# A change to a kernel

A Trainium2 kernel in Tile. Each change is traced through the code before it is run; then its result is given, and at the end why.

## The inputs

From the reference program:

~~~python
D_MODEL = 1024
BATCH = 1
SEQ = 1024
DEPTH = 1
DEC_BATCH = 1
DEC_SEQ = 32
PAST_LEN = 512
CHUNK = 64
N_META = 16
Q_BLOCK = 128
SB_HEADS = 8
SB_HEAD_DIM = 64
SB_WIDTH = SB_HEADS * SB_HEAD_DIM
HG_HEADS = 4
HG_HEAD_DIM = 128
HG_WIDTH = HG_HEADS * HG_HEAD_DIM
D_FF = 2816
EPS = 1e-6
IN_SPLITS = [SB_WIDTH, SB_WIDTH, SB_WIDTH, HG_WIDTH, HG_WIDTH, HG_WIDTH, HG_WIDTH, D_MODEL, D_MODEL]
N_IN = sum(IN_SPLITS)
kernel_name = 'streaming_stickbreak_hgrn2_macaron'
_drawn_inputs = setup_inputs
def setup_inputs(seed: int = 0) -> dict:
    key = jax.random.key(seed)
    ks = jax.random.split(key, 32)
    nrm = lambda k, s, sc: jax.random.normal(k, s, jnp.float32) * sc
    gain = lambda k, s: 1.0 + 0.02 * jax.random.normal(k, s, jnp.float32)
    L_cache = N_META + PAST_LEN
    return {
        'x_prompt': nrm(ks[0], (BATCH, SEQ, D_MODEL), 1.0),
        'x_sample': nrm(ks[1], (DEC_BATCH, DEC_SEQ, D_MODEL), 1.0),
        'cache_sb_k': nrm(ks[2], (DEPTH, DEC_BATCH, L_cache, SB_HEADS, SB_HEAD_DIM), 1.0),
        'cache_sb_v': nrm(ks[3], (DEPTH, DEC_BATCH, L_cache, SB_HEADS, SB_HEAD_DIM), 1.0),
        'state_hgrn': nrm(ks[4], (DEPTH, DEC_BATCH, HG_HEADS, HG_HEAD_DIM, HG_HEAD_DIM), 0.5),
        'meta_tokens': nrm(ks[5], (N_META, D_MODEL), 1.0),
        'ffn1_norm': gain(ks[6], (DEPTH, D_MODEL)),
        'ffn1_w_gate': nrm(ks[7], (DEPTH, D_MODEL, D_FF), D_MODEL ** -0.5),
        'ffn1_w_up': nrm(ks[8], (DEPTH, D_MODEL, D_FF), D_MODEL ** -0.5),
        'ffn1_w_down': nrm(ks[9], (DEPTH, D_FF, D_MODEL), D_FF ** -0.5),
        'mix_norm': gain(ks[10], (DEPTH, D_MODEL)),
        'w_in': nrm(ks[11], (DEPTH, D_MODEL, N_IN), D_MODEL ** -0.5),
        'b_gate': nrm(ks[12], (DEPTH, 2 * D_MODEL), 0.02),
        'hg_lb_logits': nrm(ks[13], (DEPTH + 1, HG_WIDTH), 0.1),
        'hg_out_norm': gain(ks[14], (DEPTH, HG_WIDTH)),
        'w_branch_a': nrm(ks[15], (DEPTH, SB_WIDTH, D_MODEL), SB_WIDTH ** -0.5),
        'w_branch_b': nrm(ks[16], (DEPTH, HG_WIDTH, D_MODEL), HG_WIDTH ** -0.5),
        'w_out': nrm(ks[17], (DEPTH, D_MODEL, D_MODEL), D_MODEL ** -0.5),
        'ffn2_norm': gain(ks[18], (DEPTH, D_MODEL)),
        'ffn2_w_gate': nrm(ks[19], (DEPTH, D_MODEL, D_FF), D_MODEL ** -0.5),
        'ffn2_w_up': nrm(ks[20], (DEPTH, D_MODEL, D_FF), D_MODEL ** -0.5),
        'ffn2_w_down': nrm(ks[21], (DEPTH, D_FF, D_MODEL), D_FF ** -0.5),
        'final_norm': gain(ks[22], (D_MODEL,)),
    }
def setup_inputs(seed=0):
    import zlib
    import numpy as np
    out = dict(_drawn_inputs(seed))
    spreads = {}
    factors = {'ffn1_norm': 5.47,
     'b_gate': 22.554,
     'hg_out_norm': 64.0,
     'ffn2_norm': 8.0,
     'final_norm': 7.965,
     'cache_sb_k': 8.0,
     'cache_sb_v': 6.738}
    for name, (base, spread) in spreads.items():
        noise = np.random.default_rng([zlib.crc32(name.encode()), seed]).standard_normal(out[name].shape)
        drawn = base * np.exp(spread * noise) if base else spread * noise
        out[name] = __import__('jax').numpy.asarray(drawn.astype(out[name].dtype))
    for name, factor in factors.items():
        out[name] = (out[name] * factor).astype(out[name].dtype)
    return out
~~~

## The kernel

This version passes the check below. Parts that the changes do not touch are left out, as marked.

~~~python
from contextlib import ExitStack
import numpy as np
import concourse.bass as bass
import concourse.tile as tile
from concourse import mybir
from concourse._compat import with_exitstack
F32 = mybir.dt.float32
F32R = mybir.dt.float32r
BF16 = mybir.dt.bfloat16
AF = mybir.ActivationFunctionType
ALU = mybir.AluOpType
AX = mybir.AxisListType
P = 128
D = 1024
KC = D // P
N_META = 16
SEQ = 1024
NS = 32
T = N_META + SEQ + NS
SAMP0 = N_META + SEQ
TT = ((0, 400), (400, 384), (784, 288))
TD = ((16, 384), (400, 384), (784, 288))
TW = 400
# ... lines 24 to 28 left out
D_FF = 2816
FC = D_FF // P
# ... lines 31 to 39 left out
GW = 384
LEVELS = (64, 32, 16, 8, 4, 2, 1)
NF = len(LEVELS) - 1
def _constants():
    ident = np.eye(P, dtype=np.float32)
    ones = np.ones((P, P), np.float32)
# ... lines 46 to 50 left out
    for L in LEVELS[2:]:
        same = (s[:, None] // (2 * L)) == (s[None, :] // (2 * L))
        left = (s[:, None] // L) % 2 == 0
        right = (s[None, :] // L) % 2 == 1
        masks.append((same & left & right).astype(np.float32))
    masks.append(np.eye(BL, dtype=np.float32))
    masks = np.tile(np.stack(masks, 1).reshape(BL, NF * BL), (4, 1))
    return np.ascontiguousarray(
        np.concatenate([ident, ones, causal, sample, masks], 1))
C_ID, C_ON, C_CA, C_SM, C_HG, C_END = 0, 128, 256, 384, 416, 416 + NF * BL
BANKS = {"mm": 2, "z": 4, "tr": 1, "o": 1}
def rev(ap):
    last = ap.ap[-1]
    return bass.AP(ap.tensor, ap.offset + (last[1] - 1) * last[0],
                   [list(x) for x in ap.ap[:-1]] + [[-last[0], last[1]]])
@with_exitstack
def tile_encoder_step(ctx, tc, x_prompt, x_sample, cache_k, cache_v, state_hgrn, meta_tokens,
# ... lines 68 to 72 left out
    V, A, G = nc.vector, nc.scalar, nc.gpsimd
    class InOrder:
        on, last = False, None
        def queue(self, made):
            if self.on:
                if self.last is not None:
                    tc.add_manual_dep(made.ins, self.last.name, order, reason="order")
                self.last = made.ins
            return made
        def matmul(self, *args, **more):
            return self.queue(nc.tensor.matmul(*args, **more))
        def transpose(self, *args, **more):
            return self.queue(nc.tensor.transpose(*args, **more))
    PE = InOrder()
# ... lines 87 to 93 left out
    def act(out, in_, func, **more):
        i = A.activation(out, in_, func, **more).ins
        tc.add_manual_dep(i, table["set"].name, order, reason="table")
        table["used"].append(i)
    base = ctx.enter_context(tc.tile_pool(name="base", bufs=1))
    wp = ctx.enter_context(tc.tile_pool(name="wp", bufs=3))
    banks = {}
    def psum(kind):
        if "pool" in banks:
            banks.pop("pool").__exit__(None, None, None)
        if kind is not None:
# ... lines 105 to 113 left out
        return banks["of"].tile([P, 512], F32, tag=tag, name=f"ps_{tag}", bufs=BANKS[tag])
    def two_banks(tag):
        return banks["of"].tile([P, 2, 512], F32, tag=tag, name=tag, bufs=2 if tag == "pu" else 1)
# ... lines 117 to 123 left out
    ones = cst[:, C_ON:C_ON + P]
    gains = base.tile([P, 3, KC], F32, name="gains")
# ... lines 126 to 133 left out
    class Wide:
        def __init__(self, tag, dt):
            self.tiles = [base.tile([P, KC, max(n, SLOTS[j] * QW // 2)], dt, tag=f"{tag}{j}", name=f"{tag}{j}")
                          for j, (_, n) in enumerate(TT)]
        def __getitem__(self, key):
            p, k, s = key
            for tile_, (t0, n) in zip(self.tiles, TT):
# ... lines 141 to 144 left out
    def weights(parts, own=None):
        raw = wp.tile([P, D], F32, tag="raw", name="raw", bufs=2)
# ... lines 147 to 156 left out
        if own is None:
            hi = wp.tile([P, D], F32R, tag="whi", name="whi")
# ... lines 159 to 162 left out
        V.tensor_tensor(lo, raw, hi.bitcast(F32), op=ALU.subtract)
        return hi, lo
    mark = [None]
    def products(ps, n, terms):
        last = len(terms) - 1
        for j, (wh, wl, xh, xl) in enumerate(terms):
            PE.matmul(ps[:, :n], wh, xh, start=(j == 0), stop=False)
            PE.matmul(ps[:, :n], wh, xl, start=False, stop=False)
            mark[0] = PE.matmul(ps[:, :n], wl, xh, start=False, stop=(j == last)).ins
    def ktile(w, k):
        return w[:, k * P:(k + 1) * P]
    def split(dst_h, dst_l, src):
        A.activation(dst_h, src, AF.Copy)
        V.tensor_tensor(dst_l, src, dst_h.bitcast(F32), op=ALU.subtract)
    width = [TW]
    homes = {"junk": ("ms", 1), "diag": ("ys", 1)}
# ... lines 179 to 206 stand in the diff
            waiting.pop(0)()
    def scale_rows(pool, ps, R, t0, n, eng=G):
        s = slice(t0, t0 + n)
        ms = pool.tile([P, width[0]], F32, tag="ms", name="ms", bufs=1)[:, :n]
        y = pool.tile([P, width[0]], F32, tag="ys", name="ys", bufs=1)[:, :n]
        A.activation(ms, ps[:, :n], AF.Identity, scale=1.0 / D, bias=epsb)
        act(y, ms, AF.Ln)
        act(y, y, AF.Exp, scale=-0.5)
        eng.tensor_tensor(ms, ms, y, op=ALU.mult)
        eng.tensor_tensor(ms, ms, y, op=ALU.mult)
        eng.tensor_scalar(ms, ms, -0.5, 1.5, op0=ALU.mult, op1=ALU.add)
        eng.tensor_tensor(R[:, s], y, ms, op=ALU.mult)
    def chunks(acc, t0, n):
        return [acc[:, k, t0:t0 + n] for k in range(KC)]
# ... lines 221 to 224 left out
    x1_dram = dram.tile([P, KC, T], F32, name="x1_dram")
    gate_dram = dram.tile([16, P, T], F32, name="gate_dram")
    x0_dram = dram.tile([P, KC, T], F32, name="x0_dram")
    x2_dram = dram.tile([P, KC, T], F32, name="x2_dram")
    mid_dram = [dram.tile([FC // 2, P, 2, 7, 2, qw], F32, name=f"mid{j}_dram") for j, qw in enumerate((QW, QW2))]
# ... lines 230 to 240 left out
    def slots(tag, j, dt, n=None, qw=QW):
        n = SLOTS[j] if n is None else n
        return base.tile([P, n, 4, qw], dt, tag=f"{tag}{j}", name=f"{tag}{j}s")
    def product(ps, w, x, first):
        wh, wl = w
        xh, xl = x
        n = xh.shape[-1]
        for k in range(4):
            for j, (a, b) in enumerate(((wh, xh), (wh, xl), (wl, xh))):
                mark[0] = PE.matmul(ps[:, :n], ktile(a, k), b[:, k, :], start=(first and k == 0 and j == 0),
                                    stop=(k == 3 and j == 2), skip_group_check=True).ins
    class Seven:
        def __init__(self, pool, t0, qw, w_gate, w_up, mids, tags, homes):
            self.pool, self.t0, self.qw, self.w_gate, self.w_up, self.tags = pool, t0, qw, w_gate, w_up, tags
# ... lines 255 to 261 stand in the diff
        def where(self, g, th, b):
            c = self.t0 + (2 * b + th) * self.qw
            return g[:, c:c + self.qw]
        def send(self, i, gs):
            def part(c, th):
                return gs[c][:, self.t0:].rearrange("p (b t n) -> p b t n", b=2, t=2)[:, :, th]
            def away(name, v, left=None, right=None):
                def work():
                    if left is not None:
                        V.tensor_tensor(v, left, right, op=ALU.subtract)
                    at = self.stages.pop(0) if i == FC // 2 - 1 else ("R", "st")[len(self.later) % 2]
                    shape = [P, 2, 2, self.qw]
                    if at == "R":
# ... lines 275 to 280 stand in the diff
                    nc.gpsimd.dma_start(self.mids[i, :, :, NAMES.index(name)], st.bitcast(F32))
                self.later.append(work)
            b11, b12, b21, b22 = (part(c, th) for c in range(2) for th in range(2))
            away("B11", b11)
            away("T1", b11, b12, b11)
            away("B21", b21)
            away("T3", b12, b22, b12)
# ... lines 288 to 296 stand in the diff
        def plain(self, c, before=lambda q: None, after=lambda q: None):
            qw, where = self.qw, self.where
            gw = self.ahead.pop(c) if c in self.ahead else self.block(self.w_gate, c)
            uw = self.block(self.w_up, c)
            g = self.tile("g", [P, T])
            for q in range(4):
                before(q)
                b, th = divmod(q, 2)
                pss = []
                for wh, wl in (gw, uw):
                    ps = bank(rotate=True)
                    for kh in range(2):
                        ks = slice(kh * 512, (kh + 1) * 512)
                        product(ps, (wh[:, ks], wl[:, ks]), self.B[kh, th, b], kh == 0)
                    pss.append(ps)
                after(q)
                silu(where(g, th, b), pss[0][:, :qw])
                V.tensor_tensor(where(g, th, b), pss[1][:, :qw], where(g, th, b), op=ALU.mult)
            self.gs.append(g)
# ... lines 316 to 320 left out
            h = wp.tile([P, D], F32R, tag="whi", name="whi")
# ... lines 322 to 324 left out
        def unit(self, w, i, gs, gate):
            qw, where, hilo, X = self.qw, self.where, self.hilo, self.X
            raws = []
            for x in range(2):
                raw = self.tile("raw2", [P, D]) if x else wp.tile([P, D], F32, tag="raw", name="raw", bufs=2)
                c = 2 * i + x
                nc.sync.dma_start(raw.rearrange("p (k m) -> p k m", k=KC),
                                  w[0][:, c * P:(c + 1) * P].rearrange("(k p) m -> p k m", p=P))
                raws.append(raw)
# ... lines 334 to 337 left out
            V.tensor_tensor(s1, a21, a22, op=ALU.add)
# ... lines 339 to 345 left out
            def out(c, th, b, part, ps):
                to = where(gs[c], th, b)
                if gate:
                    if part is not None:
                        V.tensor_tensor(to, part, ps[:, :qw], op=ALU.add)
                    silu(to, ps[:, :qw] if part is None else to)
                else:
                    if part is not None:
                        V.tensor_tensor(part, part, ps[:, :qw], op=ALU.add)
                    V.tensor_tensor(to, ps[:, :qw] if part is None else part, to, op=ALU.mult)
            parts = [self.tile("s", [P, 4, qw]) for b in range(2)]
            x, y, z = {}, {}, {}
            def first(b):
                x[b] = bank(rotate=True)
                product(x[b], A11, X["B11", b], True)
                A.activation(parts[b][:, 0], x[b][:, :qw], AF.Copy)
# ... lines 362 to 365 left out
            def third(b):
                product(x[b], S2, X["T2", b], False)
                A.activation(parts[b][:, 1], x[b][:, :qw], AF.Copy)
            def fourth(b):
                y[b] = bank(rotate=True)
                product(y[b], S1, X["T1", b], True)
                A.activation(parts[b][:, 2], y[b][:, :qw], AF.Copy)
# ... lines 373 to 377 left out
                out(0, 1, b, parts[b][:, 1], y[b])
            def seventh(b):
                product(x[b], A22, X["T4", b], False)
                out(1, 0, b, None, x[b])
            steps = first, second, third, fourth, fifth, sixth, seventh
            if i == FC // 2 - 1 and not gate:
                for b in range(2):
                    for step in steps:
                        step(b)
            else:
# ... lines 388 to 394 stand in the diff
                self.unit(self.w_gate, i, gs, True)
                self.unit(self.w_up, i, gs, False)
                while self.later:
                    self.later.pop(0)()
                self.send(i, gs)
        class Home:
            def __init__(self, ff, i):
                self.ff, self.i, self.at = ff, i, {}
            def load(self, b):
                ff, j = self.ff, self.i % 3
                tag, n = ((("xh0", 6), ("xh1", 6)), (("xl0", 6), ("xl1", 6)), (("xh2", 4), ("xl2", 4)))[j][b]
                t = base.tile([P, n, 2, ff.qw], F32R, tag=tag, name=f"u_{tag}")
                nc.sync.dma_start(t.bitcast(F32), ff.mids[self.i, :, b, 0:n])
                for x in range(n):
                    self.at[NAMES[x], b] = t[:, x]
            def load_rest(self):
                ff, j = self.ff, self.i % 3
                x = 6 if j < 2 else 4
                for tag, bufs in ff.homes[j]:
                    t = ff.pool.tile([P, 2, 2, ff.qw], F32R, tag=tag, name=f"u_{tag}", bufs=bufs)
                    nc.sync.dma_start(t.bitcast(F32), ff.mids[self.i, :, :, x])
                    for b in range(2):
                        self.at[NAMES[x], b] = t[:, b]
# ... lines 418 to 424 left out
        def lanes(self, w, which, own=None):
            raw = wp.tile([P, D], F32, tag="raw", name="raw", bufs=2)
# ... lines 427 to 443 left out
            V.tensor_tensor(s[:, 2], a21, a22, op=ALU.add)
# ... lines 445 to 450 left out
                sh = wp.tile([P, 4, 2, P], F32R, tag="whi", name="whi")
# ... lines 452 to 456 left out
        def down(self, w, resid, final, after, early):
            qw, last = self.qw, FC // 2 - 1
            accs = [slots("acc", j, F32, None, qw) for j in range(3)]
            self.acc = acc = [accs[m // 3][:, m % 3] for m in range(KC)]
            begun = set()
            class Job:
                def __init__(job, units, mp, b=None):
                    job.units, job.mp, job.b, job.done = units, mp, b, None
                def tile(job, tag):
                    return two_banks(tag) if job.b is None else bank("o" if tag == "pf" else "z")
                def at(job, ps):
                    return ps[:, :, :qw] if job.b is None else ps[:, :qw]
                def product(job, ps, a, x, first):
                    for b in range(2) if job.b is None else (job.b,):
                        to = ps[:, b, :qw] if job.b is None else ps[:, :qw]
                        for u, (unit, W, lane) in enumerate(job.units):
                            (wh, wl), v = W[a], unit.at[x, b]
                            for j, (p, q) in enumerate(((wh, 0), (wh, 1), (wl, 0))):
                                mark[0] = PE.matmul(to, p[:, lane], v[:, q], start=(first and u == 0 and j == 0),
                                                    stop=(u == len(job.units) - 1 and j == 2),
                                                    skip_group_check=True).ins
                def out(job, mh, th, ps):
                    m = 2 * job.mp + mh
                    if job.b is None:
# ... lines 481 to 483 left out
                    if (m, th, job.b) in begun or (m, th, None) in begun or (m, th, 0) in begun and job.b is None:
                        V.scalar_tensor_tensor(to, job.at(ps), 0.5, to, op0=ALU.mult, op1=ALU.add)
                    else:
                        begun.add((m, th, job.b))
                        A.activation(to, job.at(ps), AF.Copy, scale=0.5)
                def p1(job):
# ... lines 490 to 492 left out
                    A.activation(job.at(job.u), job.at(job.v), AF.Copy)
# ... lines 494 to 501 left out
                    job.product(job.u, "S2", "T2", False)
                    job.out(1, 0, job.u)
                def p5(job):
                    job.product(job.f, "A22", "T4", False)
                    job.out(1, 0, job.f)
                def p6(job):
                    job.product(job.u, "S1", "T1", False)
                    job.out(1, 1, job.u)
                def p7(job):
# ... lines 511 to 521 stand in the diff
                    step(job.p1)
                    if before:
                        step(before.p6)
                    step(job.p2)
                    step(job.p4 if job.done == "end" else job.p3)
                    if before:
# ... lines 528 to 533 stand in the diff
                    step(job.p5)
                    before = job
                if before.done != "end":
                    before.p6()
                before.p7()
                while queue:
                    queue.pop(0)()
            units = {}
            def add_residual(m):
                r = self.tile("s", [P, 4, qw])
                nc.sync.dma_start(r.rearrange("p q n -> p (q n)"), resid[:, m, self.t0:])
                V.tensor_tensor(acc[m], acc[m], r, op=ALU.add)
            def sends(n):
                for _ in range(n):
                    self.later.pop(0)()
# ... lines 549 to 554 stand in the diff
            sends(4)
# ... lines 556 to 562 stand in the diff
                for s in range(1, last + 1):
                    for mp in ((0, 1) if s % 2 else (2, 3)):
                        if s == last - 1 and mp == 1 or s == last and mp == 3:
                            continue
                        if mp % 2 == 0 and s < last:
                            units[s + 1] = self.home(s + 1)
                        W = ahead if s == 1 and mp == 0 else self.lanes(w, ((s - 1, mp), (s, mp)))
# ... lines 570 to 576 stand in the diff
            W3 = self.lanes(w, ((last - 1, 3), (last, 3)))
            W1 = self.lanes(w, ((last - 2, 1), (last - 1, 1)))
            W01 = self.lanes(w, ((last, 0), (last, 1)), ("raw2", "s"))
            functions(final)
            if early:
                early()
            jobs = []
            for b in range(2):
                u8, u9, u10 = (units[last - 2 + x] for x in range(3))
                jobs += [Job([(u9, W3, 0), (u10, W3, 1)], 3, b), Job([(u10, W01, 0)], 0, b),
                         Job([(u8, W1, 0), (u9, W1, 1), (u10, W01, 1)], 1, b)]
            jobs[2].done, jobs[5].done = lambda: after(0), "end"
            run(jobs)
            for work in after(1):
                work()
            PE.on, PE.last = False, None
    with tc.tile_pool(name="f1", bufs=2) as pool:
        ff = Seven(pool, 0, QW, ffn1_w_gate, ffn1_w_up, mid_dram[0],
                   dict(g=("g", 4), s=("s", 2), S=("S", 2), raw2=("raw2", 2)),
                   ((("xe2", 1),), (("xe3", 1),), (("xe0", 1), ("xe1", 1), ("st", 1))))
        B, X = ff.B, ff.X
        def f32s(tag, bufs=2):
# ... lines 599 to 609 left out
        G.memset(odds, 0.0)
        rows = []
        for q in range(4):
            for h in range(2):
# ... lines 614 to 616 left out
                rows.append(xt)
# ... lines 618 to 622 left out
        R = base.tile([P, T], F32, tag="R", name="R")
        functions("silu_and_others")
        def scales(tiles):
# ... lines 626 to 628 left out
            for j, xt in enumerate(tiles):
                for h in range(2):
                    junk = temp(pool, "junk")
                    A.activation(junk.bitcast(BF16)[:, :512], xt[:, h * 512:(h + 1) * 512], AF.Square,
                                 accum_out=ss[:, h, j:j + 1])
            ms, y, r1 = ss[:, 0, :m], ss[:, 1, :m], ss[:, 2, :m]
            V.tensor_tensor(ms, ms, y, op=ALU.add)
            V.tensor_scalar(ms, ms, 1.0 / D, EPS, op0=ALU.mult, op1=ALU.add)
            G.tensor_tensor(y, ms, half[:, :m], op=ALU.pow)
            V.tensor_tensor(r1, y, y, op=ALU.mult)
            V.tensor_tensor(ms, ms, r1, op=ALU.mult)
            V.tensor_scalar(ms, ms, -0.5, 1.5, op0=ALU.mult, op1=ALU.add)
            V.tensor_tensor(r1, y, ms, op=ALU.mult)
            return [r1[:, j:j + 1] for j in range(m)]
        def spread(q, r1, odd):
            diag = temp(pool, "diag")
            ps = bank(rotate=True)
            for h in range(2):
                c = slice(h * P, (h + 1) * P)
                G.tensor_scalar(diag[:, c], ident, r1[h], None, op0=ALU.mult)
                PE.matmul(ps[:, c], ones, diag[:, c], start=True, stop=True)
            p, c = slice(32 * q, 32 * q + ODD), slice(2 * P, QW)
            G.tensor_scalar(diag[p, c], ident[p, p], odd[p], None, op0=ALU.mult)
            PE.matmul(ps[:, c], ones[p], diag[p, c], start=True, stop=True)
            A.activation(R[:, q * QW:(q + 1) * QW], ps[:, :QW], AF.Copy)
        hi, lo = ([slots(tag, j, F32R) for j in range(3)] for tag in ("xh", "xl"))
# ... lines 655 to 658 left out
        last = [extra(j, F32) for j in range(2)]
        def value(kh, th, b):
            return last[b] if (kh, th) == (1, 0) else plain[b][:, {(0, 0): 0, (0, 1): 1, (1, 1): 2}[kh, th]]
        def columns(q):
            b, th = divmod(q, 2)
            for kh in range(2):
                x0 = f32s("s")
                v = value(kh, th, b)
                for k in range(4):
# ... lines 668 to 674 left out
                    V.scalar_tensor_tensor(v[:, k], ps[:, :QW], gains[:, 0, 4 * kh + k:4 * kh + k + 1],
                                           R[:, q * QW:(q + 1) * QW], op0=ALU.mult, op1=ALU.mult)
# ... lines 677 to 703 left out
        def columns_ahead(q):
            if q == 0:
                r = scales(rows[0:2] + [odds])
                found.append(r[2])
# ... lines 708 to 717 left out
        for b in range(2):
            X["T4", b] = B[0, 1, b]
            split(*X["T4", b], t4s[b])
            X["B11", b], X["B21", b], X["B22", b] = B[0, 0, b], B[1, 0, b], B[1, 1, b]
        ff.rest()
        fed = {}
        homes.update(sq=("S", 2))
        def early1():
            fed["w"] = weights([(w_in[0][:, COL_ZF:COL_ZF + P], KC)])
        def after1(b):
# ... lines 728 to 740 stand in the diff
        xh, xl, R = xh1, xl1, R1
        def project(col, evac, tiles=TT):
            project_all([(col, evac)], tiles)
        def project_all(units, tiles=TT, rotate=False, between=None, ahead=()):
            ws = list(ahead) + [weights([(w_in[0][:, col:col + P], KC)]) for col, _ in units[len(ahead):]]
            pending = []
            for t0, n in tiles:
                for (wh, wl), (_, evac) in zip(ws, units):
                    ps = bank("mm", rotate=rotate)
                    products(ps, n, [(ktile(wh, k), ktile(wl, k), xh[:, k, t0:t0 + n], xl[:, k, t0:t0 + n])
# ... lines 751 to 761 stand in the diff
        def zf_unit(h):
            def evac(ps, t0, n):
                z = oab[:, h, t0:t0 + n]
                V.tensor_tensor(z, ps[:, :n], R[:, t0:t0 + n], op=ALU.mult)
                raw_gates.append(z)
                if not waiting:
                    if table["name"] != "sigmoid_and_others":
                        functions("sigmoid_and_others")
                    while raw_gates:
                        z = raw_gates.pop(0)
# ... lines 772 to 778 stand in the diff
        project_all([gate_spec(pool, j) for j in js], TD)
    def gate_unit(pool, j):
        gate_units(pool, [j])
    def gate_spec(pool, j):
        def evac(ps, t0, n):
            st = pool.tile([P, GW], F32, tag="gst", name="gst", bufs=2)
            V.tensor_tensor(st[:, :n], ps[:, :n], R[:, t0:t0 + n], op=ALU.mult)
            nc.sync.dma_start(gate_dram[j, :, t0:t0 + n], st[:, :n])
        return COL_GA + j * P, evac
    units = list(range(16))
    fill = (1, 0, 1, 1, 0, 1, 1, 0, 1, 1, 1, 0)
    with tc.tile_pool(name="hg", bufs=1) as pool:
        def g_unit(h):
            def evac(ps, t0, n):
                st = pool.tile([P, GW], F32, tag="gst", name="gst", bufs=2)
                sg = oab[:, 4 + h, t0:t0 + n]
                V.tensor_tensor(sg, ps[:, :n], R[:, t0:t0 + n], op=ALU.mult)
                act(st[:, :n], sg, AF.Sigmoid)
                V.scalar_tensor_tensor(sg, sg, hgn[:, h:h + 1], st[:, :n], op0=ALU.mult, op1=ALU.mult)
            return COL_G + h * P, evac
        project_all([zf_unit(3)], TT, True)
        for h in range(HG):
            project_all([g_unit(h)], TD, True)
# ... lines 802 to 808 left out
        V.tensor_tensor(lsum, lg[:, 0, :], lg[:, 1, :], op=ALU.add)
# ... lines 810 to 813 left out
        V.tensor_tensor(lb, lg[:, 0, :], lg[:, 1, :], op=ALU.add)
        V.tensor_tensor(lb, lb, lg[:, 0, :], op=ALU.subtract)
        omlb = base.tile([P, HG], F32, name="omlb")
        V.tensor_scalar(omlb, lb, -1.0, 1.0, op0=ALU.mult, op1=ALU.add)
        scs = [pool.tile([P, P], F32, name=f"sc{j}") for j in range(2)]
        for t in scs:
            G.memset(t, 0.0)
        heads = {}
        def head_units(h):
            qs, ivs, ims = heads.setdefault(h, ([], [], []))
            def evac_q(ps, t0, n):
                q = pool.tile([P, GW], F32, tag="q", name="q", bufs=4)
                V.tensor_tensor(q[:, :n], ps[:, :n], R[:, t0:t0 + n], op=ALU.mult)
                qs.append(q)
            project(COL_QH + h * P, evac_q, TD)
            def evac_i(ps, t0, n):
                ih = pool.tile([P, TW], F32, tag="ih", name="ih", bufs=2)
                V.tensor_tensor(ih[:, :n], ps[:, :n], R[:, t0:t0 + n], op=ALU.mult)
                def rows():
# ... lines 833 to 841 left out
                    ivs.append(iv)
                    if n != GW:
                        im = pool.tile([NS, P], F32, tag="im", name="im", bufs=3)
                        A.activation(im[:w], pt[:w, 3 * P:], AF.Copy)
                        ims.append(im)
                return rows
            project(COL_IH + h * P, evac_i)
        def decays(f, kg, q, r0, wr, wf):
# ... lines 850 to 859 left out
            ms = [m]
            prod, x = f[:, r0:r0 + wr], 0
            by_block = {}
            for L in (1, 2, 4, 8, 16, 32):
# ... lines 864 to 884 left out
                ms.append(m)
# ... lines 886 to 898 left out
            last = None
# ... lines 900 to 903 left out
            if wr > wf:
# ... lines 905 to 910 left out
                last = by_block[32][:, wf // 32:wf // 32 + 1]
            return ms[::-1], qe, kd, (total, last)
        behind_meta = pool.tile([P, N_META + 1], F32, name="behind_meta")
        G.memset(behind_meta[:, N_META:], 1.0)
        head_units(0)
        for h in range(HG):
            qs, ivs, ims = heads.pop(h)
            S = None
            for g, (t0, n) in enumerate(TT):
# ... lines 920 to 926 left out
                V.tensor_scalar(f[:, :n], oab[:, h, t0:t0 + n], omlb[:, h:h + 1], lb[:, h:h + 1],
                                op0=ALU.mult, op1=ALU.add)
                kg = pool.tile([P, TW], F32, tag="kg", name="kg", bufs=2)
                V.tensor_scalar(kg[:, :n], f[:, :n], -1.0, 1.0, op0=ALU.mult, op1=ALU.add)
                wf = npr * P
                ms, qe, kd, total = decays(f, kg, q, r0, wr, wf)
# ... lines 933 to 943 left out
                def scores(pp, c, blocks):
                    for l in range(NF):
                        for i in range(blocks):
                            x = c + i * BL
                            fine = l < NF - 1
                            left = ms[l + 2][:, x:x + BL] if fine else kg[:, r0 + x:r0 + x + BL]
                            right = ms[l + 2][:, x:x + BL] if fine else q[:, x:x + BL]
# ... lines 951 to 956 left out
                    V.tensor_reduce(sd[:rows], pm[:rows].rearrange("p (l t) -> p t l", l=NF), axis=AX.X, op=ALU.add)
                    return sd
                def chunk(j):
                    c = j * P
                    pp = bank("z")
                    PE.matmul(pp[0:64, 0:64], ms[0][:, c:c + 64], ms[0][:, c + 64:c + P], start=True, stop=True)
                    for x in (0, 64):
                        PE.matmul(pp[x:x + BL, 64:96], ms[1][:, c + x:c + x + BL], ms[1][:, c + x + BL:c + x + 64],
                                  start=True, stop=True)
                    sd = scores(pp, c, 4)
                    sc = scs.pop(0)
                    scs.append(sc)
# ... lines 969 to 971 left out
                    for i in range(4):
                        rows = slice(i * BL, (i + 1) * BL)
                        (G if i < 2 else V).tensor_copy(sc[rows, rows], sd[rows])
# ... lines 975 to 988 left out
                for j in range(npr):
                    c = j * P
                    if j >= 1 and j + 1 < npr:
                        ready.append(chunk(j + 1))
                    sc = ready.pop(0)
# ... lines 994 to 996 left out
                    V.scalar_tensor_tensor(new, S, total[0][:, j:j + 1], pU[:, c:c + P],
                                           op0=ALU.mult, op1=ALU.add)
                    S = new
                if g == 2:
# ... lines 1001 to 1008 left out
                    V.scalar_tensor_tensor(new, Sin, total[1], pU[:, 3 * P:], op0=ALU.mult, op1=ALU.add)
                    nc.sync.dma_start(o_shg[0, 0, h], new)
                    nc.sync.dma_start(o_phg[0, 0, h], S)
                if fill[3 * h + g] == 2:
                    gate_unit(pool, units.pop(0))
                sq = pool.tile([P, GW], F32, tag="gst", name="sq", bufs=2)
                A.activation(sq[:, :wr], po[:, :wr], AF.Square)
                pn = bank("z")
                PE.matmul(pn[:, :wr], ones, sq[:, :wr], start=True, stop=True)
                xs = pool.tile([P, GW], F32, tag="xs", name="xs")
                y = pool.tile([P, GW], F32, tag="y", name="y")
                V.tensor_scalar(xs[:, :wr], pn[:, :wr], 1.0 / P, EPS, op0=ALU.mult, op1=ALU.add)
# ... lines 1021 to 1034 left out
    with tc.tile_pool(name="at", bufs=1) as pool:
        ends = pool.tile([P, 2 * NS], F32, name="ends")
        G.memset(ends, 0.0)
        def keep(f, p, name):
            t = (pool.tile([P, NS], F32, tag="keep", name="keep", bufs=4) if name == "k"
                 else oab[:, p, SAMP0:SAMP0 + NS])
            A.activation(t, f[:, SAMP0:SAMP0 + NS], AF.Copy)
            return t
        def fine(p):
            out = []
            for name in "qk":
                out.append([pool.tile([P, SEQ], F32R, tag=name + x, name=name + x) for x in "hl"])
# ... lines 1047 to 1051 left out
        def weigh(parts, n, carry):
            rows = parts[-1][0].stop
            left = pool.tile([P, 513], F32, tag="left", name="left", bufs=4)
            at = pool.tile([P, 512], F32, tag="aa", name="aa", bufs=4)
            st = left[:, 512 - n:512]
# ... lines 1057 to 1068 left out
        def flip(at, rows, cols, tag="tr"):
# ... lines 1070 to 1158 left out
        class Cached:
# ... lines 1160 to 1164 left out
                kc = pool.tile([P, 5, P], F32, tag="raw", name="kc", bufs=3)
# ... lines 1166 to 1188 left out
            def flips(self):
                p, both = self.p, self.both
                qs, ks, vs = (samp[p][x] for x in "qkv")
                if p % 2 == 0:
                    both["zs"] = pool.tile([P, 560], F32, tag="kt", name="zs")
# ... lines 1194 to 1239 left out
        def projected(p, name):
            f = pool.tile([P, T], F32, tag="raw", name="raw", bufs=3)
# ... lines 1242 to 1245 left out
            def done():
# ... lines 1247 to 1321 left out
        both = [{"vc": [], "vs": []} for _ in range(2)]
        pieces += [Cached(p, both[p // 2]) for p in range(4)] + [Sample(2 * x, both[x]) for x in range(2)]
        late = []
        first = stream(pair_units(0))
# ... lines 1326 to 1330 left out
        PE.on = True
        while late:
            late.pop(0)()
        stages = [[x for x in pieces if getattr(x, "p", 0) == p and isinstance(x, (Whole, Ends))] for p in range(4)]
        stages.append(pieces[-6:])
        share = {}
        for count, stage in zip(todo, stages):
# ... lines 1338 to 1357 left out
        PE.on = False
    oh, ol = big("xh", F32R), big("xl", F32R)
    for t0, n in TD:
        for k in range(KC):
            split(oh[:, k, t0:t0 + n], ol[:, k, t0:t0 + n], oab[:, k, t0:t0 + n])
    width[0] = GW
    with tc.tile_pool(name="f2", bufs=2) as pool:
        acc = big("acc", F32)
        for t0, n in TD:
            nc.sync.dma_start(acc[:, :, t0:t0 + n], x1_dram[:, :, t0:t0 + n])
        def merge(m):
            wh, wl = weights([(w_branch_a[0][:, m * P:(m + 1) * P], 4), (w_branch_b[0][:, m * P:(m + 1) * P], 4)])
# ... lines 1370 to 1386 left out
        R2 = base.tile([P, T], F32, tag="R", name="R")
# ... lines 1388 to 1390 left out
        B, X = ff.B, ff.X
        homes.update(tot=("ga", 2), sq=("gb", 2), junk=("ms", 1))
        def squares(t0, n):
            tots = []
            for first, last, eng in ((0, 4, G), (4, KC, V)):
                tot = temp(pool, "tot")
                A.activation(tot[:, :n], acc[:, first, t0:t0 + n], AF.Square)
                for k in range(first + 1, last):
                    sq = temp(pool, "sq")
# ... lines 1400 to 1402 left out
            def finish():
# ... lines 1404 to 1408 left out
            waiting.append(finish)
# ... lines 1410 to 1429 left out
        def sums(b):
            def f32s(tag):
                return ff.tile(tag, [P, 4, QW2])
            def less(out, kh, th, other, oh=None):
                cuts = sorted({x for q in (2 * b, 2 * b + 1) for c, _, w in pieces(q) for x in (c, c + w)})
                def at(kh, th, c, w):
# ... lines 1436 to 1471 left out
        def out_block(cs, mids, last):
            ws = [weights([(w_out[0][c * P:(c + 1) * P, :], 1)], ff.spare if x == 2 else None) for x, c in enumerate(cs)]
# ... lines 1474 to 1502 left out
        PE.on = True
        out_block((5, 6, 7), [mids.pop(m) for m in range(5, KC)], True)
        ff.plain(0, after=lambda q: finish_one())
        PE.on, PE.last = False, None
# ... lines 1507 to 1514 left out
        def after2(half):
            if not found:
                found.append(base.tile([P, D], F32, tag="R", name="gfin"))
# ... lines 1518 to 1554 left out
def kernel(**inputs):
# ... lines 1556 to 1559 left out
    for name in _INS + ["const"]:
        a = _constants() if name == "const" else np.ascontiguousarray(inputs[name])
        arrays[f"in_{name}_dram"] = a
        args.append(nc.dram_tensor(f"in_{name}_dram", a.shape, mybir.dt.from_np(a.dtype), kind="ExternalInput").ap())
    for i, shape in enumerate(_OUTS):
        args.append(nc.dram_tensor(f"out_{i}_dram", shape, F32, kind="ExternalOutput").ap())
# ... lines 1566 to 1569 left out
~~~

## The check

Each version is built for the chip and then run in the instruction-level simulator with its race detector on. The run must end, and the outputs must be finite and agree with the reference within bounds. A version can fail by a data race, a semaphore race, a deadlock, NaN or inf, wrong values, a read of memory that it has not written, or a refusal by the build. The simulator fills memory that was never written with NaN and refuses most reads of bytes that still belong to an earlier tile. Tile gives a tile its slot at its first write; tiles of one tag take their slots in the order in which the code first writes them, while other ready work may be reordered; a deadlock over slots is found when the kernel is built. The race detector takes semaphore waits and drains, with what follows from them, as order. Queue order serves between TensorE's matmuls and transposes, except in the row-tile case below; on another engine it does not order a compute instruction's write after an earlier compute instruction's read, whatever the distance. It also counts as data races, when nothing orders them, two engines on one PSUM bank and 32-partition quadrant, reads included; two matmuls from different row tiles of one tiling mode into one bank and quadrant; and two Pool instructions in which different Q7 cores both read or both write the same 16 partitions, the cores being counted from each operand's start partition. A wait on an engine's compute instruction covers its earlier compute instructions. Most reads of SBUF or PSUM bytes last written under another tensor's name are refused, padding included.

## Change 1, to the kernel above

~~~diff
--- before.py
+++ after.py
@@ -179,28 +179,36 @@
     def temp(pool, tag, bufs=2):
         tag, bufs = homes.get(tag, (tag, bufs))
         return pool.tile([P, width[0]], F32, tag=tag, name=f"t_{tag}", bufs=bufs)
-    def normalise(pool, srcs, xh, xl, j, R, t0, n):
+    def normalise(pool, srcs, xh, xl, j, R, t0, n, together=True):
         s = slice(t0, t0 + n)
-        for k in range(KC):
+        tots = {}
+        def gain(k):
             g = gains[:, j, k:k + 1]
             A.activation(xh[:, k, s], srcs[k], AF.Copy, scale=g)
             V.scalar_tensor_tensor(xl[:, k, s], srcs[k], g, xh[:, k, s].bitcast(F32),
                                    op0=ALU.mult, op1=ALU.subtract)
-        tots = []
-        for first, last, eng in ((0, 5, G), (5, KC, V)):
-            tot = temp(pool, "ys" if tots else "ms", 1)
-            A.activation(tot[:, :n], srcs[first], AF.Square)
-            for k in range(first + 1, last):
+        def square(k):
+            first = k < 5
+            if first not in tots:
+                tots[first] = temp(pool, "ms" if first else "ys", 1)
+                A.activation(tots[first][:, :n], srcs[k], AF.Square)
+            else:
                 sq = temp(pool, "sq")
                 A.activation(sq[:, :n], srcs[k], AF.Square)
-                eng.tensor_tensor(tot[:, :n], tot[:, :n], sq[:, :n], op=ALU.add)
-            tots.append(tot)
+                (G if first else V).tensor_tensor(tots[first][:, :n], tots[first][:, :n], sq[:, :n], op=ALU.add)
+            if len(tots) == 2 and k == 7:
+                waiting.append(finish)
         def finish():
             ps = bank(rotate=True)
-            PE.matmul(ps[:, :n], ones, tots[0][:, :n], start=True, stop=False)
-            PE.matmul(ps[:, :n], ones, tots[1][:, :n], start=False, stop=True)
+            PE.matmul(ps[:, :n], ones, tots[True][:, :n], start=True, stop=False)
+            PE.matmul(ps[:, :n], ones, tots[False][:, :n], start=False, stop=True)
             scale_rows(pool, ps, R, t0, n)
-        waiting.append(finish)
+        def both(k):
+            gain(k)
+            square(k)
+        if together:
+            return [lambda k=k: both(k) for k in (0, 5, 1, 2, 6, 3, 4, 7)]
+        return [lambda k=k: gain(k) for k in range(KC)] + [lambda k=k: square(k) for k in (0, 5, 1, 2, 6, 3, 4, 7)]
     waiting = []
     def finish_one():
         while waiting:
@@ -255,7 +263,7 @@
             self.mids, self.homes = mids, homes
             self.B, self.X, self.ahead = {}, {}, {}
             self.gs, self.later, self.groups = [], [], 0
-            self.stages = ["R", "st", "s", "s", "R", "st", "s"]
+            self.stages = ["R", "e", "e", "st", "s", "s", "R"]
         def tile(self, name, shape, dt=F32):
             tag, bufs = self.tags[name]
             return self.pool.tile(shape, dt, tag=tag, name=name, bufs=bufs)
@@ -275,6 +283,8 @@
                         st = base.tile(shape, F32R, tag="R", name="st")
                     elif at == "st":
                         st = self.pool.tile(shape, F32R, tag="st", name="st", bufs=1)
+                    elif at == "e":
+                        st = self.early.pop(0)
                     else:
                         st = self.tile(at, shape, F32R)
                     split(st[:, :, 0], st[:, :, 1], v)
@@ -288,9 +298,9 @@
             away("B22", b22)
             away("T2", b22, b22, b11)
             away("T4", b21, b21, b22)
-        def tick(self):
+        def tick(self, every=2):
             self.groups += 1
-            if self.later and self.groups % 2:
+            if self.later and self.groups % every == 0:
                 self.later.pop(0)()
         def block(self, w, c):
             return weights([(w[0][:, c * P:(c + 1) * P], KC)])
@@ -388,7 +398,7 @@
                 for step in steps:
                     for b in range(2):
                         step(b)
-                    self.tick()
+                    self.tick(1 if i == FC // 2 - 1 else 2)
         def rest(self):
             for i in range(1, FC // 2):
                 gs = [self.tile("g", [P, T]) for _ in range(2)]
@@ -511,11 +521,11 @@
                     job.product(job.u, "S4", "B22", False)
                     job.out(0, 1, job.u)
             def run(jobs):
-                queue, count = [], [0]
+                queue, count, every = [], [0], [1]
                 def step(product):
                     product()
                     count[0] += 1
-                    if queue and count[0] % 5 == 0:
+                    if queue and count[0] % every[0] == 0:
                         queue.pop(0)()
                 before = None
                 for job in jobs:
@@ -528,6 +538,7 @@
                         step(before.p7)
                         if before.done:
                             queue += before.done()
+                            every[0] = max(1, 20 // len(queue))
                     step(job.p3 if job.done == "end" else job.p4)
                     if job.done == "end":
                         step(job.p6)
@@ -549,6 +560,8 @@
             PE.on = True
             W = self.lanes(w, ((0, 2), (0, 3)))
             units.update({i: self.Home(self, i) for i in range(2)})
+            self.early = [self.pool.tile([P, 2, 2, qw], F32R, tag=tag, name="st", bufs=bufs)
+                          for tag, bufs in self.homes[2][:2]]
             for i in range(2):
                 units[i].load_rest()
                 units[i].load(0)
@@ -556,7 +569,9 @@
             for i in range(2):
                 units[i].load(1)
             ahead = self.lanes(w, ((0, 0), (1, 0)), ("raw2", None))
-            run([Job([(units[0], W, l)], 2 + l, b) for b in range(2) for l in range(2)])
+            jobs = [Job([(units[0], W, l)], 2 + l, b) for b in range(2) for l in range(2)]
+            jobs[-1].done = "end"
+            run(jobs)
             sends(3)
             adds = {2: (0,), 3: (4,), 4: (1, 2), 5: (5, 6), 6: (3,), 7: (7,)}
             def steps():
@@ -570,7 +585,10 @@
                         if mp % 2:
                             for m in adds.get(s, ()):
                                 add_residual(m)
-                        yield Job([(units[s - 1], W, 0), (units[s], W, 1)], mp)
+                        job = Job([(units[s - 1], W, 0), (units[s], W, 1)], mp)
+                        if s == last and mp == 2:
+                            job.done = "end"
+                        yield job
             psum("pairs")
             run(steps())
             psum("singles")
@@ -728,13 +746,16 @@
             if "R" not in fed:
                 fed.update(xh=big("xh", F32R), xl=big("xl", F32R), R=base.tile([P, T], F32, tag="R", name="R"))
             flat = [a.rearrange("p q n -> p (q n)") for a in ff.acc]
-            for t0, n in TT[1:] if b else TT[:1]:
+            works = []
+            def keep(t0, n):
                 for m in range(KC):
                     nc.sync.dma_start(x1_dram[:, m, t0:t0 + n], flat[m][:, t0:t0 + n])
-                normalise(pool, [a[:, t0:t0 + n] for a in flat], fed["xh"], fed["xl"], 1, fed["R"], t0, n)
-            return []
+            for t0, n in TT[1:] if b else TT[:1]:
+                keep(t0, n)
+                works += normalise(pool, [a[:, t0:t0 + n] for a in flat], fed["xh"], fed["xl"], 1, fed["R"], t0, n,
+                                   not b)
+            return works
         ff.down(ffn1_w_down, x0_dram, "natural_log_exp_and_others", after1, early1)
-        waiting.pop(0)()
         xh1, xl1, R1 = fed["xh"], fed["xl"], fed["R"]
         homes.clear()
         oab = big("acc", F32)
@@ -751,11 +772,11 @@
                                      for k in range(KC)])
                     if pending:
                         pending.pop()()
+                    if between and wh is ws[0][0]:
+                        between()
                     later = evac(ps, t0, n)
                     if later:
                         pending.append(later)
-                    if between:
-                        between()
             if pending:
                 pending.pop()()
         raw_gates = []
@@ -772,7 +793,7 @@
                         act(z, z, AF.Sigmoid)
             return COL_ZF + h * P, evac
         PE.on = True
-        project_all([zf_unit(h) for h in range(3)], TT, True, lambda: waiting and waiting.pop(0)(),
+        project_all([zf_unit(h) for h in range(3)], TT, True, lambda: waiting.pop(0)(),
                     [fed["w"]])
         PE.on, PE.last = False, None
     def gate_units(pool, js):
~~~

### Trace

1. The hunks in order.
 - `normalise` returns a list of closures instead of emitting. The `ms` and `ys` total tiles, the `sq` tiles and `waiting.append(finish)` move into `square`.
 - `stages` becomes `R, e, e, st, s, s, R`.
 - The `"e"` branch pops `self.early`.
 - `tick(every=2)` changes the pacing of `later`.
 - `unit` ticks at every step for the last pair.
 - `run` gets `every[0]`.
 - `every[0]` is recomputed after `done()`.
 - `self.early` makes two tiles, in the first FFN of tags `xe0` and `xe1`.
 - The first `run` and `steps()` mark their last job `"end"`.
 - `after1` returns closures, and the `waiting.pop(0)()` after `ff.down` is gone.
 - `project_all` calls `between` before `evac`, once per tile, on the first unit only.
 - The `between` lambda pops unconditionally.

2. Work inside `normalise`. The square order is 0, 5, 1, 2, 6, 3, 4, 7. k=0 makes `tots[True]` with tag `ms`, k=5 makes `tots[False]` with tag `ys`, and the rest are added by G or V. At k=7 both exist, so `finish` is appended once per tile. All eight k are covered, and `tots[True]` sums k=0..4 as before. `finish` is defined after `square` but is looked up when called. The arithmetic is unchanged.

3. Does the queue drain? `jobs[2].done = lambda: after(0)` returns 8 works with `together` true, so `every[0] = max(1, 20 // 8) = 2`. Whatever remains leaves through `while queue: queue.pop(0)()` at the end of `run`. So finish 0 is appended before `for work in after(1): work()`, which appends finishes 1 and 2. `waiting` then holds exactly three.

4. The pops. `between and wh is ws[0][0]` is true once per tile, and TT has three tiles. Three pops meet three entries, so the unconditional `waiting.pop(0)` never hits an empty list.

5. Stages. `away` is called seven times and there are seven stages. The sends are `sends(4)` and `sends(3)`, and `self.early` is set before `sends(4)`. Work 1 uses `R`, works 2 and 3 use the early tiles, work 4 uses `st`, then come `s, s, R`. In the first FFN `homes[2][:2]` gives `xe0` and `xe1` with bufs 1, shape `[P, 2, 2, qw]` F32R, equal to `shape`. Their first write is in the works. There unit 2's `load_rest` takes `xe0`, `xe1` and `st` later in code order, after the DMAs out. That closes.

6. The `"end"` marks. In the first `run` the marked job is the last of the list, and in `steps()` s=10, mp=2 is the last yielded, because mp=3 is skipped at `s == last and mp == 3`. So `before.done` with the string "end" is never reached at `queue += before.done()`, which needs a following job. The bodies of p2 and p3 are left out in part, so their bank use is not judged.

7. Slots of tag `ms`, bufs 1, in code order. All of `after(0)` and `after(1)` is emitted inside `ff.down`. The first writes are therefore total 0, total 1, total 2 and only then, from the three `finish` calls in `project_all`, `ms` of finish 0, of finish 1 and of finish 2. The tag `ys` has the same order. Tile keeps this order within a tag.
 - Total 1 can be written once total 0 is released, which is after finish 0's matmuls.
 - Total 2 needs finish 1's matmul.
 - `A.activation(ms, ps[:, :n], AF.Identity, ...)` of finish 0 needs total 2 released, which needs finish 2's matmuls.
 So R for tile 0 cannot exist until the TensorE work of all three finishes is done. The question is whether finish 2's matmuls can be reached without R.

8. The old code by hand. Finish 0 is popped before `project_all`. Then come products z0 t0, evac, finish 1, products z1 t0, evac, finish 2. PSUM tiles held up to that point are f0, z0t0, f1, z1t0 and f2, five in all. PSUM has 8 banks and `BANKS` sums to 2+4+1+1 = 8. Five fit, so finish 2 runs, total 2 is released, and the chain unwinds.

9. The new code by hand. The call is `project_all([zf_unit(h) for h in range(3)], TT, True, ...)` with three units per tile.
 - Tile 0: z0t0 products, finish 0, evac; z1t0, evac; z2t0, evac.
 - Tile 1: z0t1, finish 1, evac; z1t1, evac; z2t1, evac.
 - Tile 2: z0t2 products, finish 2.
 The PSUM tiles first written by the time finish 2's matmul is written are z0t0, f0, z1t0, z2t0, z0t1, f1, z1t1, z2t1, z0t2 and f2: ten tiles of `[P, 512]` F32, one 2 KiB bank each.

10. Can any of the earlier ones be freed first? A z tile of tile 0 is released by `V.tensor_tensor(z, ps[:, :n], R[:, t0:t0 + n], op=ALU.mult)`, which reads R[:, 0:400], written by the end of finish 0's `scale_rows`. That starts with the `ms` of finish 0, blocked by step 7. A z tile of tile 1 needs R from finish 1, whose `ms` comes after finish 0's `ms`. The bank f0 is freed by the same blocked activation, and f1 likewise. None of the first eight can be freed. The ninth, z0t2, has no bank.

11. Could finish 2's matmul go ahead of z0t2's products? `PE.on = True` stands before `project_all`, and `products` and `finish` both use `PE.matmul`, whose `queue` ties each matmul to the one before with `add_manual_dep`. So finish 2's matmuls stay behind z0t2's products. The body of `bank` is left out, but no rotation can yield more than 8 banks; the Trainium skill's PSUM page states 8 banks of 2 KiB per partition. An uneven rotation only blocks sooner.

12. Could the slot order be evaded? The totals of tile 2 are first written by `A.activation(tots[first][:, :n], srcs[k], AF.Square)` inside `works`, run at `for work in after(1): work()`. The only printed pops of `waiting` between there and `zf_unit` are those in `project_all`, so no finish precedes total 2. `temp` with tag `ms` resolves to bufs 1 in the same f1 `pool` that `scale_rows` uses. The cycle is: ms of finish 0 → total 2's release → finish 2's matmul → z0t2's bank → an evac or f0's read → ms of finish 0.

13. Remaining places. `not b` orders gains before squares for the second half; gains touch only `xh`, `xl`, `srcs` and a column of `gains`, so they wait on no total. `sq` has tag `S`, bufs 2, and its adds follow the totals. The `x1_dram` DMAs only read the accumulators. The changed `tick` moves work only within `later`, which is emptied by `while self.later` before the next `send`. None of these adds an unordered access.

14. Weighing. The cycle over tag `ms` and the PSUM banks holds on every schedule, and it is met when the kernel is built. Nothing else found competes with it. The forecast is a deadlock over slots found by the build, with a small remainder for the unseen body of `bank`.

Verdict before the run: it deadlocks (chance of passing: 9 in 100).

### Result

The version deadlocked.

~~~text
DeadlockException: Deadlock detected!
Tile whi_8874 (needed by I-8876, InstActivation from kernel.py::162) is waiting for a slot of tag 'whi' (without tag= or offset=, a tile's tag is its name) of pool 'wp' (bufs=3); all of that tag's slots are held by whi_8112, whi_8578, whi_8584.
Tile raw_9052 (needed by I-9053, InstDMACopy from kernel.py::152) is waiting for a slot of tag 'raw' (without tag= or offset=, a tile's tag is its name) of pool 'wp' (bufs=2); all of that tag's slots are held by raw_8872, raw_8959.
Tile ms_8616 (needed by I-8618, InstActivation from kernel.py::220) is waiting for a slot of tag 'ms' (without tag= or offset=, a tile's tag is its name) of pool 'f1' (bufs=1); all of that tag's slots are held by t_ms_8551.
Tile ps_tr_8768 (needed by I-8769, InstMatmult from kernel.py::83) is waiting for a slot of tag 'tr' of pool 'singles' (bufs=1); all of that tag's slots are held by ps_tr_8588.
If the tiles on a line above must be live at the same time, raise bufs= for their tag or give some of them another tag.
  line 1587, in kernel: with tile.TileContext(nc) as tc:
~~~

## Trying a fix

Steps 7 to 12 found this fault: `t_ms_8551` is tile 2's total, `ms_8616` finish 0's, and `ps_tr_8768`, behind `ps_tr_8588`, z0t2's bank behind z0t0's. All three finishes must precede any wait on `R`, so the three units of the first tile should pop them.

~~~diff
--- before.py
+++ after.py
@@ -773,5 +773,5 @@
                     if pending:
                         pending.pop()()
-                    if between and wh is ws[0][0]:
+                    if between and t0 == tiles[0][0]:
                         between()
                     later = evac(ps, t0, n)
~~~

Three units in the first tile pop exactly three finishes. By finish 2's matmuls six single-bank tiles are written, z0t0, f0, z1t0, f1, z2t0 and f2, so eight banks suffice and `ms` is released. The sigmoids again start at z2t0's evac, after the last `Exp`. The risk is a race or a wrong value in the early staging tiles or the new pacing, which the build's deadlock hid; the trace found none. Chance of passing: 84 in 100.

The patched version passed the check.

The pass confirms that popping three finishes over tile 0's units ends the deadlock; the patched version was not run on a chip. The patch cures the fault and gives up one finish per tile; the move before `evac` stays. "All three finishes must precede any wait on `R`" is too strong: z0t0's `evac` waits earlier in code. Finish 2 needs each PSUM tile first written up to and including its own to find a bank without `R`. Separate slots for the totals are another place to mend.

## Why change 1 failed

A wait for a slot is safe only if the instruction that frees the slot can be reached without the waiting one; here the PSUM banks taken on the way count too. This follows from Tile's first-write order, and the eight banks also stand in the Trainium skill's PSUM page. The passing kernel popped finish 0 before `project_all` and the others after the first two evacs: five banks, so finish 2 ran.

On a chip. The build stops while the instructions are being ordered, so no program exists and nothing reaches a chip.

The trace in hindsight. The forecast before the run was right, and by the real cause: steps 7 to 12 decided it. Recounted: three finishes, five banks in the old order, ten PSUM tiles up to f2 with z0t2 ninth, `20 // 8` = 2, seven stages, the last yielded job at s=10 with mp=2. All agree with the code. Step 11 could not see the body of `bank` and rested on the total of 8 banks; the message agrees with it. Step 6 left the unseen parts of p2 and p3 open; the patched version keeps those `"end"` marks and passed. Step 1 is too wide on `unit`: for the last pair only the gate unit ticks at every step, since the branch `if i == FC // 2 - 1 and not gate:` has no tick. The deadlock does not turn on this. No second fault showed.

To carry over. When a change delays work that frees a one-slot tag, list the first writes of that tag in code order and count the PSUM banks taken up to and including the freeing matmul's own; if an earlier consumer of those banks waits on a later holder of the tag, compare the count with 8, and the count of each PSUM tag with its `bufs`.
